# A change to a kernel

A Trainium2 kernel in Tile. Each change is traced through the code before it is run; then its result is given, and at the end why.

## The inputs

From the reference program:

~~~python
D_MODEL = 1024
BATCH = 1
SEQ = 128
DEPTH = 2
DEC_BATCH = 1
DEC_SEQ = 512
PAST_LEN = 128
GRID_W = 64
N_MOD = 9
D_FF = 2816
EPS = 1e-6
POOL_GROUPS = 4
POOL_GW = 64
POOL_W = POOL_GROUPS * POOL_GW
POOL_WINDOWS = (2, 4, 8, 16)
SGU_GROUPS = 4
SGU_GW = 64
SGU_W = SGU_GROUPS * SGU_GW
CHUNK = 128
MLA_HEADS = 8
QK_NOPE = 64
QK_ROPE = 32
V_HEAD = 64
Q_LORA = 256
KV_LORA = 128
MLA_W = MLA_HEADS * V_HEAD
ROPE_THETA = 10000.0
Q_BLOCK = 128
CONV_W = 256
CONV_K = 3
N_BRANCH = 4
IN_WIDTHS = (POOL_W, SGU_W, SGU_W, Q_LORA, KV_LORA, QK_ROPE, CONV_W, CONV_W, CONV_W)
IN_SPLITS = tuple(int(v) for v in np.cumsum(IN_WIDTHS)[:-1])
D_IN = int(sum(IN_WIDTHS))
kernel_name = 'hybrid_diffusion_parallel_mixer_step'
_drawn_inputs = setup_inputs
def setup_inputs(seed: int = 0) -> dict:
    key = jax.random.key(seed)
    ks = iter(jax.random.split(key, 40))
    def nrm(shape, scale):
        return jax.random.normal(next(ks), shape, jnp.float32) * scale
    def gain(shape):
        return 1.0 + nrm(shape, 0.02)
    D, L = D_MODEL, DEPTH
    return {
        'x_prompt': nrm((BATCH, SEQ, D), 1.0),
        'x_sample': nrm((DEC_BATCH, DEC_SEQ, D), 1.0),
        'cache_ckv': nrm((DEC_BATCH, DEPTH, PAST_LEN, KV_LORA), 1.0),
        'cache_krope': nrm((DEC_BATCH, DEPTH, PAST_LEN, QK_ROPE), 1.0),
        'c': nrm((DEC_BATCH, D), 1.0),
        'c_ctx': nrm((D,), 1.0),
        'w_mod': nrm((L, D, N_MOD * D), 0.5 * D ** -0.5),
        'b_mod': nrm((L, N_MOD * D), 0.01),
        'g_pre': gain((L, 3, D)),
        'g_post': gain((L, 3, D)),
        'w_ffn_gu': nrm((L, 2, D, 2 * D_FF), D ** -0.5),
        'w_ffn_dn': nrm((L, 2, D_FF, D), D_FF ** -0.5),
        'w_in': nrm((L, D, D_IN), D ** -0.5),
        'w_pool': nrm((L, POOL_GROUPS, POOL_GW, POOL_GW), POOL_GW ** -0.5),
        'pool_scale': gain((L, POOL_W)),
        'g_sgu': gain((L, SGU_W)),
        'w_sgu': nrm((L, SGU_GROUPS, CHUNK, CHUNK), CHUNK ** -0.5),
        'b_sgu': 1.0 + nrm((L, SGU_GROUPS, CHUNK), 0.01),
        'g_q': gain((L, Q_LORA)),
        'w_uq': nrm((L, Q_LORA, MLA_HEADS * (QK_NOPE + QK_ROPE)), Q_LORA ** -0.5),
        'g_kv': gain((L, KV_LORA)),
        'w_ukv': nrm((L, KV_LORA, MLA_HEADS * (QK_NOPE + V_HEAD)), KV_LORA ** -0.5),
        'conv_w': nrm((L, CONV_K, CONV_W), CONV_K ** -0.5),
        'w_br_pool': nrm((L, POOL_W, D), POOL_W ** -0.5),
        'w_br_sgu': nrm((L, SGU_W, D), SGU_W ** -0.5),
        'w_br_mla': nrm((L, MLA_W, D), MLA_W ** -0.5),
        'w_br_conv': nrm((L, CONV_W, D), CONV_W ** -0.5),
        'w_gate': nrm((L, D, N_BRANCH * D), D ** -0.5),
        'b_gate': nrm((L, N_BRANCH * D), 0.01),
        'w_o': nrm((L, D, D), D ** -0.5),
    }
def setup_inputs(seed=0):
    import zlib
    import numpy as np
    out = dict(_drawn_inputs(seed))
    spreads = {}
    factors = {'cache_ckv': 8.0,
     'cache_krope': 8.0,
     'b_mod': 2.977,
     'g_post': 5.329,
     'pool_scale': 8.0,
     'g_sgu': 8.0,
     'b_sgu': 8.0,
     'g_q': 8.0,
     'g_kv': 2.87,
     'b_gate': 8.0}
    for name, (base, spread) in spreads.items():
        noise = np.random.default_rng([zlib.crc32(name.encode()), seed]).standard_normal(out[name].shape)
        drawn = base * np.exp(spread * noise) if base else spread * noise
        out[name] = __import__('jax').numpy.asarray(drawn.astype(out[name].dtype))
    for name, factor in factors.items():
        out[name] = (out[name] * factor).astype(out[name].dtype)
    return out
~~~

## The kernel

This version passes the check below. Parts that the changes do not touch are left out, as marked.

~~~python
from contextlib import ExitStack
import numpy as np
import concourse.bass as bass
import concourse.tile as tile
from concourse import mybir
from concourse.masks import make_identity
F32 = mybir.dt.float32
F32R = mybir.dt.float32r
BF16 = mybir.dt.bfloat16
I32 = mybir.dt.int32
AF = mybir.ActivationFunctionType
ALU = mybir.AluOpType
AX = mybir.AxisListType
P = 128
DEPTH = 2
D = 1024
KC = 8
TP = 128
TS = 512
T = TP + TS
HW = T // 2
NJ = 22
PARTS = (8, 7, 7)
HEADS = 8
NK = TP + 128 + TS
EPS = 1e-6
SM_SCALE = 96.0 ** -0.5
PADW = 672
PO, SO = 8, 152
PTW = 5 * 256 + P
WN = 4 * NK + 2 * 1152 + 2 * PTW + T
Z_KV, Z_KR, Z_CQ, Z_ZP, Z_T, Z_C, Z_SQ = 0, T, 2 * T, 4 * T, 4 * T + 2 * PADW, 4 * T + 5 * PADW, 4 * T + 7 * PADW
LN2 = 0.6931471805599453
C_BMOD, C_GPRE, C_GPOST, C_BGATE = 0, 72, 96, 120
C_PSC, C_GSGU, C_GQ, C_GKV, C_CONV = 152, 154, 156, 158, 159
C_N = 165
IN_UNITS = ("ckv", "kr", "cq0", "cq1", "zp0", "zp1", "zc0", "zx0", "zb0",
            "zc1", "zx1", "zb1", "u0", "u1")
class Task:
    def __init__(self, name, fn, units=(), side=0, gen=(), lo="v"):
        self.name, self.fn, self.units, self.side, self.gen, self.lo = name, fn, units, side, gen, lo
class Kernel:
    def __init__(self, tc, ctx, a):
        self.tc, self.nc, self.ctx, self.a = tc, tc.nc, ctx, a
        self.n = 0
    def nm(self, s):
        self.n += 1
        return f"{s}_{self.n}"
    def setup(self):
        tc, nc, ctx, a = self.tc, self.nc, self.ctx, self.a
        pool = lambda name, bufs, **kw: ctx.enter_context(tc.tile_pool(name=name, bufs=bufs, **kw))
        self.const = pool("const", 1)
        self.slots = pool("slots", 1)
        self.wp = pool("wp", 3)
        self.tp = pool("tp", 4)
        self.psum = pool("psum", 4, space=bass.MemoryType.PSUM)
        self.dram = pool("dram", 1, space=bass.MemoryType.DRAM)
        c = self.const
        self.ones = c.tile([P, P], F32, name="ones")
        nc.vector.memset(self.ones, 1.0)
        self.ident = c.tile([P, P], F32, name="ident")
        make_identity(nc, self.ident)
        self.rsb = c.tile([P, 1], F32, name="rsb")
        nc.vector.memset(self.rsb, 0.5 * LN2 * (127.0 - 0.0430))
        self.par, self.mod, self.co = [], [], []
        for l in range(DEPTH):
            pt = c.tile([P, C_N], F32, name=f"par{l}")
            nc.scalar.dma_start(pt, a["params"][l])
            self.par.append(pt)
            self.mod.append(c.tile([P, 72, 2], F32, name=f"mod{l}"))
            self.co.append(c.tile([P, 6, KC, 2], F32, name=f"co{l}"))
        self.bg = c.tile([P, DEPTH, 32], F32, name="bg")
        for l in range(DEPTH):
            nc.vector.tensor_scalar_mul(self.bg[:, l, :], self.par[l][:, C_BGATE:C_BGATE + 32], 0.5)
        self.d_sc = self.dram.tile([P, 2, D], F32, name="d_sc")
        self.d_x = self.dram.tile([P, KC, T], F32, name="d_x")
        self.d_acc = self.dram.tile([KC, P, T], F32, name="d_acc")
    def ps(self):
        return self.psum.tile([P, 2, 512], F32, tag="ps", name=self.nm("ps"))
    def t3(self):
        return self.tp.tile([P, HW], F32, tag="t3", name=self.nm("t3"), bufs=5)
    def t6(self):
        return self.tp.tile([P, T], F32, tag="t6", name=self.nm("t6"), bufs=4)
    def s6(self):
        return self.tp.tile([P, T], F32, tag="s6", name=self.nm("s6"), bufs=3)
    def slot(self, s, dt):
        return self.slots.tile([P, KC, T], dt, tag=s, name=self.nm("slot" + s))
    def start_stream(self, tasks):
        self.plan = [(u, t.lo) for t in tasks for u in t.units]
        self.i_dma = self.i_split = self.i_get = 0
        self.raw, self.spl = {}, {}
    def unit_tile(self, w, dt, tag):
        if w > 256:
            return self.wp.tile([P, 1024], dt, tag=tag, name=self.nm(tag))[:, :w]
        return self.sp.tile([P, 256], dt, tag="s" + tag, name=self.nm("s" + tag), bufs=2 if tag == "raw" else 3)[:, :w]
    def advance(self, upto):
        nc = self.nc
        n = len(self.plan)
        while self.i_split < min(n, upto):
            while self.i_dma < min(n, self.i_split + 3):
                ap, _ = self.plan[self.i_dma]
                w = ap.shape[-1]
                if w <= 256 and self.sp is None:
                    break
                r = self.unit_tile(w, F32, "raw")
                nc.sync.dma_start(r, ap)
                self.raw[self.i_dma] = r
                self.i_dma += 1
            if self.i_split not in self.raw:
                return
            r = self.raw.pop(self.i_split)
            w = r.shape[-1]
            h = self.unit_tile(w, F32R, "wh")
            lo = self.unit_tile(w, F32R, "wl")
            self.split(h, lo, r, nc.gpsimd if self.plan[self.i_split][1] == "g" else nc.vector)
            self.spl[self.i_split] = (h, lo)
            self.i_split += 1
    def split(self, h, lo, src, eng=None):
        self.nc.scalar.copy(h, src)
        (eng or self.nc.vector).tensor_sub(lo, src, h.bitcast(F32))
    def run(self, tasks):
        self.start_stream(tasks)
        self.gens = {}
        self.sp = None
        for t in tasks:
            n = len(t.units)
            self.advance(self.i_get + n)
            ws = [self.spl.pop(self.i_get + k) for k in range(n)]
            self.i_get += n
            t.fn(*ws)
            if n:
                self.advance(self.i_get + 2)
            for _ in range(t.side):
                if self.side is not None:
                    next(self.side, None)
            for name, k in t.gen:
                for _ in range(k):
                    next(self.gens[name], None)
    def mm3(self, out, sts, mvs):
        nc = self.nc
        n = len(sts)
        for k in range(n):
            (sh, sl), (mh, ml) = sts[k], mvs[k]
            nc.tensor.matmul(out, sh, mh, start=(k == 0), stop=False)
            nc.tensor.matmul(out, sh, ml, start=False, stop=False)
            nc.tensor.matmul(out, sl, mh, start=False, stop=(k == n - 1))
    def proj(self, ps, w, nk, mv, halves=(0, 1), k0=0, first=True, last=True):
        wh, wl = w
        mh, ml = mv
        nc = self.nc
        for k in range(nk):
            ws = slice(k * P, (k + 1) * P)
            for i, (st, m) in enumerate(((wh, mh), (wh, ml), (wl, mh))):
                for hf in halves:
                    nc.tensor.matmul(ps[:, hf, :HW], st[:, ws], m[:, k0 + k, hf * HW:(hf + 1) * HW],
                                     start=(first and k == 0 and i == 0),
                                     stop=(last and k == nk - 1 and i == 2))
    def rsqrt(self, y, v, tmp):
        nc = self.nc
        nc.scalar.activation(y, v.bitcast(I32), AF.Exp, bias=self.rsb[:], scale=-0.5 * LN2 * 2.0 ** -23)
        for c in (1.5 + 1.67e-4, 1.5):
            nc.vector.scalar_tensor_tensor(tmp, y, -0.5, v, op0=ALU.mult, op1=ALU.mult)
            nc.vector.tensor_mul(tmp, tmp, y)
            nc.vector.scalar_tensor_tensor(y, tmp, c, y, op0=ALU.add, op1=ALU.mult)
    def rms_r(self, y, ssq, scale):
        nc = self.nc
        n = ssq.shape[-1]
        ps = self.ps()
        for i in range(n // HW):
            nc.tensor.matmul(ps[:, i, :HW], self.ones, ssq[:, i * HW:(i + 1) * HW], start=True, stop=True)
        v, tmp = (self.t3(), self.t3()) if n == HW else (self.t6(), self.t6())
        if n == HW:
            nc.vector.tensor_scalar(v, ps[:, 0, :HW], scale, EPS, op0=ALU.mult, op1=ALU.add)
        else:
            nc.vector.tensor_scalar(v.rearrange("p (a b) -> p a b", a=2), ps[:, :, :HW], scale, EPS,
                                    op0=ALU.mult, op1=ALU.add)
        self.rsqrt(y, v, tmp)
    def cond_silu(self):
        nc, a = self.nc, self.a
        sc = self.fp.tile([P, 2, D], F32, tag="sc", name=self.nm("sc"))
        self.sc = sc
        if self.sc_ready:
            nc.gpsimd.dma_start(sc, self.d_sc)
            return
        nc.scalar.dma_start(sc, a["cond"].partition_broadcast(P))
        th = self.fp.tile([P, 2 * D], F32, tag="th", name="th", bufs=1)
        th = th.rearrange("p (a b) -> p a b", a=2)
        nc.scalar.activation(th, sc, AF.Tanh, scale=0.5)
        nc.vector.tensor_scalar(th, th, 1.0, 0.5, op0=ALU.add, op1=ALU.mult)
        nc.vector.tensor_mul(sc, sc, th)
        nc.gpsimd.dma_start(self.d_sc, sc)
        self.sc_ready = True
    def mods(self, todo):
        nc, a = self.nc, self.a
        loads = {}
        def load(i):
            l, s, c = todo[i]
            wm = self.fp.tile([P, D], F32, tag="wm", name=self.nm("wm"), bufs=2)
            nc.gpsimd.dma_start(wm, a["w_mod"][l, s * KC + c])
            loads[i] = wm
        for i in range(len(todo)):
            if i == 0:
                load(0)
            if i + 1 < len(todo):
                load(i + 1)
            l, s, c = todo[i]
            wm = loads.pop(i)
            ch = s * KC + c
            for j in range(2):
                junk = self.fp.tile([P, D], BF16, tag="junk", name=self.nm("junk"), bufs=1)
                nc.vector.tensor_tensor_reduce(
                    junk, wm, self.sc[:, j, :], 1.0, self.par[l][:, C_BMOD + ch:C_BMOD + ch + 1],
                    ALU.mult, ALU.add, self.mod[l][:, ch, j:j + 1])
# ... lines 214 to 216 left out
    def section_done(self, l, s):
        nc = self.nc
        which, st = s % 3, s // 3
        m = self.mod[l][:, s * KC:(s + 1) * KC, :]
        if which == 1:
            g = self.par[l][:, C_GPRE + st * KC:C_GPRE + (st + 1) * KC]
            for j in range(2):
                nc.vector.scalar_tensor_tensor(self.co[l][:, st, :, j], m[:, :, j], 1.0, g,
                                               op0=ALU.add, op1=ALU.mult)
        elif which == 2:
            g = self.par[l][:, C_GPOST + st * KC:C_GPOST + (st + 1) * KC]
            for j in range(2):
                nc.vector.scalar_tensor_tensor(self.co[l][:, 3 + st, :, j], m[:, :, j],
                                               0.5 if st == 1 else 0.25, g,
                                               op0=ALU.mult, op1=ALU.mult)
    def segs(self, hf):
        return ((0, TP, 0), (TP, HW, 1)) if hf == 0 else ((HW, T, 1),)
    def chain(self, hf, post=None, pre=None, out=None):
        nc = self.nc
        s = slice(hf * HW, (hf + 1) * HW)
        if post is not None:
            l, st = post
            ge = self.co[l][:, 3 + st]
            r1 = self.R[:, s]
            self.rms_r(r1, self.ssq[:, s], 0.25 / D)
            yield
        if pre is not None:
            acc = self.acc[:, s]
        for c in range(KC):
            if post is not None:
                t = self.t3()
                nc.vector.tensor_mul(t, self.f[:, c, s], r1)
                for (b, e, cd) in self.segs(hf):
                    nc.vector.scalar_tensor_tensor(self.x[:, c, b:e], t[:, b - hf * HW:e - hf * HW],
                                                   ge[:, c, cd:cd + 1], self.x[:, c, b:e],
                                                   op0=ALU.mult, op1=ALU.add)
            if out is not None:
                nc.sync.dma_start(out[:, c, s], self.x[:, c, s])
            if pre is not None:
                if c == 0:
                    nc.scalar.activation(acc, self.x[:, c, s], AF.Square)
                else:
                    q = self.t3()
                    nc.scalar.activation(q, self.x[:, c, s], AF.Square)
                    nc.gpsimd.tensor_add(acc, acc, q)
            yield
        if pre is None:
            return
        l, st = pre
        r2 = self.R[:, s]
        self.rms_r(r2, acc, 1.0 / D)
        yield
        for c in range(KC):
            t = self.t3()
            h = self.t3()
            nc.vector.tensor_mul(t, self.x[:, c, s], r2)
            for (b, e, cd) in self.segs(hf):
                nc.scalar.activation(h[:, b - hf * HW:e - hf * HW], t[:, b - hf * HW:e - hf * HW],
                                     AF.Identity, bias=self.mod[l][:, 3 * st * KC + c, cd:cd + 1],
                                     scale=self.co[l][:, st, c, cd:cd + 1])
            self.split(self.hn[0][:, c, s], self.hn[1][:, c, s], h)
            yield
    def evac_branch(self, ps, c, hf, prev):
        nc = self.nc
        s = slice(hf * HW, (hf + 1) * HW)
        if prev:
            nc.vector.tensor_add(self.f[:, c, s], self.f[:, c, s], ps[:, hf, :HW])
        else:
            nc.scalar.copy(self.f[:, c, s], ps[:, hf, :HW])
        if c == 0:
            nc.scalar.activation(self.ssq[:, s], self.f[:, c, s], AF.Square)
        else:
            q = self.t3()
            nc.scalar.activation(q, self.f[:, c, s], AF.Square)
            nc.gpsimd.tensor_add(self.ssq[:, s], self.ssq[:, s], q)
    def boundary(self, prev, cur, post, pre):
        tasks = []
        def begin():
            prev["tail_begin"]()
            self.ssq, self.acc, self.R = self.s6(), self.s6(), self.s6()
            if pre is not None:
                if prev["hn"] is not None:
                    self.hn = prev["hn"]()
                else:
                    self.hn = (self.slot(self.hs[0], F32R), self.slot(self.hs[1], F32R))
            for hf in (0, 1):
                self.gens[hf] = self.chain(hf, post, pre, self.a["y"] if pre is None else None)
        def switch():
            prev["end"]()
            if pre is not None:
                self.h = self.hn
                cur["switch"]()
        def finish():
            for _ in self.gens[0]:
                pass
            if cur is not None:
                cur["begin"]()
        fst, snd = 1, 0
        tasks.append(Task("b_begin", begin))
        for c in range(KC):
            tasks.append(prev["tail"](c, fst))
        for c in range(KC):
            t = prev["tail"](c, snd)
            t.lo = "g" if c % 2 else "v"
            t.gen = ((fst, (1, 1, 1, 2, 2, 2, 1, 99)[c]),)
            tasks.append(t)
        tasks.append(Task("b_switch", switch))
        if cur is None:
            tasks.append(Task("b_fin", finish))
            return tasks
        for i, mk in enumerate(cur["head"]):
            t = mk(fst)
            t.lo = "g" if i % 2 else "v"
            t.gen = ((snd, (1, 3, 3, 2, 1, 99)[min(i, 5)]),)
            tasks.append(t)
        tasks.append(Task("b_fin", finish))
        for mk in cur["head"]:
            tasks.append(mk(snd))
        return tasks
    def ffn(self, l, st, mod_todo):
        a, nc = self.a, self.nc
        wg = a["w_gu"][2 * l + st // 2]
        wd = a["w_dn"][2 * l + st // 2]
        S = {}
        def begin():
            self.ph = ExitStack()
            self.fp = self.ph.enter_context(self.tc.tile_pool(name=self.nm("ffn"), bufs=1))
            self.side = None
            if mod_todo:
                self.cond_silu()
                self.side = self.mods(mod_todo)
            S["act"] = None
        def end():
            if self.side is not None:
                for _ in self.side:
                    pass
            self.side = None
            self.ph.close()
        def gate(j, jj, halves, side=0):
            def fn(w):
                if jj == 0 and S.get("part") != j:
                    S["part"] = j
                    S["act"] = [self.fp.tile([P, PARTS[0], T], F32R, tag=f"act{i}", name=self.nm("act"))
                                for i in range(2)]
                ps = self.ps()
                self.proj(ps, w, KC, self.h, halves)
                t = S["t", jj] = self.t6()
                for v, p in self.views(t, ps, halves):
                    nc.scalar.activation(v, p, AF.Tanh, scale=0.5)
                    nc.vector.scalar_tensor_tensor(v, v, 1.0, p, op0=ALU.add, op1=ALU.mult)
            return Task("gate", fn, (wg[j, 0],), side)
        def up(j, jj, halves, side=0):
            def fn(w):
                ps = self.ps()
                self.proj(ps, w, KC, self.h, halves)
                t = S["t", jj]
                for v, p in self.views(t, ps, halves):
                    nc.vector.tensor_mul(v, v, p)
                s = slice(halves[0] * HW, (halves[-1] + 1) * HW)
                self.split(S["act"][0][:, jj, s], S["act"][1][:, jj, s], t[:, s])
            return Task("up", fn, (wg[j, 1],), side)
        nhead = 3
        head = []
        for j in range(nhead):
            head.append(lambda hf, j=j: gate(j, j, (hf,)))
            head.append(lambda hf, j=j: up(j, j, (hf,)))
        mid = []
        j0 = 0
        for part, nj in enumerate(PARTS):
            for jj in range(nj):
                if j0 + jj >= nhead:
                    mid.append(gate(j0 + jj, jj, (0, 1), 1))
                    mid.append(up(j0 + jj, jj, (0, 1), 1))
            if part == len(PARTS) - 1:
                break
            for c in range(KC):
                def dn(w, c=c, part=part, nj=nj):
                    if c == 0 and part == 0:
                        self.f = self.slot(self.fs, F32)
                    ps = self.ps()
                    self.proj(ps, w, nj, S["act"])
                    fv = self.f[:, c, :].rearrange("p (a b) -> p a b", a=2)
                    if part == 0:
                        nc.scalar.copy(fv, ps[:, :, :HW])
                    else:
                        nc.vector.tensor_add(fv, fv, ps[:, :, :HW])
                mid.append(Task("down", dn, (wd[c][:, j0 * P:(j0 + nj) * P],), 1))
            j0 += nj
        def tail(c, hf):
            def fn(w):
                ps = self.ps()
                self.proj(ps, w, PARTS[-1], S["act"], (hf,))
                self.evac_branch(ps, c, hf, True)
            return Task("down2", fn, (wd[c][:, j0 * P:NJ * P],))
        return head, mid, tail, begin, end
    def views(self, t, ps, halves):
        if len(halves) == 2:
            return [(t.rearrange("p (a b) -> p a b", a=2), ps[:, :, :HW])]
        hf = halves[0]
        return [(t[:, hf * HW:(hf + 1) * HW], ps[:, hf, :HW])]
    def mixer(self, l):
        a, nc = self.a, self.nc
        par = self.par[l]
        iu = {n: a["w_in"][l, i] for i, n in enumerate(IN_UNITS)}
        M = {}
        dve, act, pool = nc.vector, nc.scalar, nc.gpsimd
        two = lambda t: t.rearrange("p (a b) -> p a b", a=2)
        def switch():
            self.ph = ExitStack()
            M["p"] = self.ph.enter_context(self.tc.tile_pool(name=self.nm("mix"), bufs=1))
            self.sp = M["p"]
            M["Z"] = M["p"].tile([P, WN], F32, tag="W", name=self.nm("Z"))
        def begin():
            pool.dma_start(self.d_x, self.x)
            sa = M["A"] = self.slots.tile([P, KC * T], F32, tag=self.xs, name=self.nm("sa"))
            M["cs"] = sa[:, KC * T - T:]
            pool.dma_start(M["cs"], a["rope"])
            M["att"] = sa[:, 2 * T + P:6 * T + P].rearrange("p (a t) -> p a t", a=4)
            sb = self.slots.tile([P, KC * T], F32R, tag=self.fs, name=self.nm("sb"))
            M["sb"] = sb
            M["cqn"] = [sb[:, i * 2 * T:(i + 1) * 2 * T].rearrange("p (a t) -> p a t", a=2) for i in range(2)]
            o = 4 * T
            M["ckvT"] = [sb[:, o + i * NK:o + (i + 1) * NK] for i in range(2)]
            for b in (0, 3):
                M["br", b] = [M["p"].tile([P, 2, T], F32R, tag=f"br{b}{i}", name=self.nm("br")) for i in range(2)]
            M["ck"], M["kr"] = sa[:, 0:NK], sa[:, NK:2 * NK]
            pool.dma_start(M["ck"][:, TP:TP + 128], a["c_ckv"][l])
            pool.dma_start(M["kr"][64:96, TP:TP + 128], a["c_kr"][l])
        def in_raw(name, o, hf):
            def fn(w):
                ps = self.ps()
                self.proj(ps, w, KC, self.h, (hf,))
                s = slice(hf * HW, (hf + 1) * HW)
                Z = M["Z"]
                act.copy(Z[:, o + s.start:o + s.stop], ps[:, hf, :HW])
                sq = {"ckv": 0, "cq0": T, "cq1": T}.get(name)
                if sq is not None:
                    d = Z[:, Z_SQ + sq + s.start:Z_SQ + sq + s.stop]
                    if name == "cq1":
                        q = self.t3()
                        act.activation(q, ps[:, hf, :HW], AF.Square)
                        pool.tensor_add(d, d, q)
                    else:
                        act.activation(d, ps[:, hf, :HW], AF.Square)
            return Task("in_" + name, fn, (iu[name],))
        def padded(buf, hf):
            if hf == 0:
                return ((slice(PO, PO + TP), slice(0, TP)), (slice(SO, SO + HW - TP), slice(TP, HW)))
            return ((slice(SO + HW - TP, SO + TS), slice(0, HW)),)
        def pads(x):
            pool.memset(x[:, 0:PO], 0.0)
            pool.memset(x[:, PO + TP:SO], 0.0)
            pool.memset(x[:, SO + TS:PADW], 0.0)
        def zp_buf(cc):
            return M["Z"][:, Z_ZP + cc * PADW:Z_ZP + (cc + 1) * PADW]
        def in_zp(cc, hf):
            def fn(w):
                ps = self.ps()
                self.proj(ps, w, KC, self.h, (hf,))
                x = zp_buf(cc)
                if hf == 1:
                    pads(x)
                for d, sl in padded(x, hf):
                    act.copy(x[:, d], ps[:, hf, sl])
            return Task("in_zp", fn, (iu[f"zp{cc}"],))
        head = [lambda hf: in_raw("ckv", Z_KV, hf), lambda hf: in_raw("kr", Z_KR, hf),
                lambda hf: in_raw("cq0", Z_CQ, hf), lambda hf: in_raw("cq1", Z_CQ + T, hf),
                lambda hf: in_zp(0, hf), lambda hf: in_zp(1, hf)]
        def norm_kv():
            Z = M["Z"]
# ... lines 487 to 489 left out
            for d, b, e in ((0, 0, TP), (TP + 128, TP, T)):
                dve.scalar_tensor_tensor(ck[:, d:d + e - b], Z[:, Z_KV + b:Z_KV + e], par[:, C_GKV:C_GKV + 1],
                                         r[:, b:e], op0=ALU.mult, op1=ALU.mult)
            self.split(M["ckvT"][0], M["ckvT"][1], ck)
            pool.dma_start(a["s_ckv"][l], ck[:, 0:TP])
            kr = M["kr"]
            rope(kr, Z[:, Z_KR:Z_KR + T], ((0, 0, TP), (TP + 128, TP, T)))
            pool.dma_start(a["s_kr"][l], kr[64:96, 0:TP])
        def norm_q():
            Z = M["Z"]
            r = self.t6()
            self.rms_r(r, Z[:, Z_SQ + T:Z_SQ + 2 * T], 1.0 / 256)
            for i in range(2):
                n = self.t6()
                dve.scalar_tensor_tensor(n, Z[:, Z_CQ + i * T:Z_CQ + (i + 1) * T], par[:, C_GQ + i:C_GQ + i + 1],
                                         r, op0=ALU.mult, op1=ALU.mult)
                self.split(M["cqn"][0][:, i, :], M["cqn"][1][:, i, :], n)
        def rope(dst, src, segs):
            t1, t2 = self.t6(), self.t6()
            cs = M["cs"]
            if len(src.shape) == 3:
                v = lambda x: x.rearrange("p (a b) -> p a b", a=2)
            else:
                v = lambda x: x
            dve.tensor_mul(v(t1)[64:96], src[96:128], v(cs)[96:128])
            dve.tensor_mul(v(t2)[64:96], src[64:96], v(cs)[64:96])
            for d, b, e in segs:
                pool.tensor_add(dst[64:96, d:d + e - b], t1[64:96, b:e], t2[64:96, b:e])
        def pooling(cc):
# ... lines 519 to 522 left out
            if cc == 0:
                pool.tensor_add(s2[64:128, 2:PADW - 1], s1[64:128, 1:PADW - 2], s1[64:128, 3:PADW])
            else:
                pool.tensor_add(s2[:, 2:PADW - 1], s1[:, 1:PADW - 2], s1[:, 3:PADW])
                pool.tensor_add(s1[:, 4:PADW - 3], s2[:, 2:PADW - 5], s2[:, 6:PADW - 1])
                pool.tensor_add(s2[64:128, 8:PADW - 7], s1[64:128, 4:PADW - 11], s1[64:128, 12:PADW - 3])
            lo, hi = PO, PADW - PO
            dve.tensor_mul(ic[0:64, lo:hi], s1[0:64, lo:hi], ic[0:64, lo:hi])
            dve.tensor_mul(ic[64:128, lo:hi], s2[64:128, lo:hi], ic[64:128, lo:hi])
            t = self.t6()
            for o, b, n in ((PO, 0, TP), (SO, TP, TS)):
                dve.tensor_sub(t[:, b:b + n], ic[:, o:o + n], x[:, o:o + n])
            self.split(M["br", 0][0][:, cc, :], M["br", 0][1][:, cc, :], t)
        def pool_out(cc):
            def fn(w):
                ps = self.ps()
                d = [M["br", 0][i][:, cc:cc + 1, :] for i in range(2)]
                self.proj(ps, [x[:, cc * P:(cc + 1) * P] for x in w], 1, d)
                t = self.t6()
                dve.tensor_scalar_mul(two(t), ps[:, :, :HW], par[:, C_PSC + cc:C_PSC + cc + 1])
                self.split(d[0][:, 0, :], d[1][:, 0, :], t)
            return Task("pool_out", fn, (a["w_pool"][l],))
        def conv_buf(i):
            return M["Z"][:, Z_C + i * PADW:Z_C + (i + 1) * PADW]
        def in_zc(w):
            ps = self.ps()
            self.proj(ps, w, KC, self.h)
            for hf in range(2):
                for d, sl in padded(None, hf):
                    act.copy(conv_buf(0)[:, d], ps[:, hf, sl])
        def in_zx(w, cc):
# ... lines 554 to 557 left out
            for hf in range(2):
                for d, sl in padded(None, hf):
                    dve.tensor_mul(x[:, d], z[:, d], ps[:, hf, sl])
            lo, hi = PO, PADW - PO
            y = z
            tap = lambda k: par[:, C_CONV + k * 2 + cc:C_CONV + k * 2 + cc + 1]
            dve.tensor_scalar_mul(y[:, lo:hi], x[:, lo - 1:hi - 1], tap(0))
            dve.scalar_tensor_tensor(y[:, lo:hi], x[:, lo:hi], tap(1), y[:, lo:hi], op0=ALU.mult, op1=ALU.add)
            dve.scalar_tensor_tensor(y[:, lo:hi], x[:, lo + 1:hi + 1], tap(2), y[:, lo:hi],
                                     op0=ALU.mult, op1=ALU.add)
        def in_zb(w, cc):
            ps = self.ps()
            self.proj(ps, w, KC, self.h)
            t = self.t6()
            for hf in range(2):
                for d, sl in padded(None, hf):
                    dve.tensor_mul(t[:, hf * HW + sl.start:hf * HW + sl.stop], conv_buf(0)[:, d], ps[:, hf, sl])
            self.split(M["br", 3][0][:, cc, :], M["br", 3][1][:, cc, :], t)
        def conv(cc):
            return [Task("in_zc", in_zc, (iu[f"zc{cc}"],)),
                    Task("in_zx", lambda w: in_zx(w, cc), (iu[f"zx{cc}"],)),
                    Task("in_zb", lambda w: in_zb(w, cc), (iu[f"zb{cc}"],))]
        def att_begin():
            W = M["p"].tile([P, WN], F32R, tag="W", name=self.nm("W"))
# ... lines 582 to 599 left out
        G = {}
        def gate(c, i):
            def fn(w):
                ps = self.ps()
                self.proj(ps, w, KC, self.h)
                G[c, i] = t = self.t6()
                act.activation(two(t), ps[:, :, :HW], AF.Tanh, scale=0.5,
                               bias=self.bg[:, l, i * KC + c:i * KC + c + 1])
            return Task("mgate", fn, (a["w_gate"][l, i, c],))
        def branch(c, i):
            def fn(*ws):
                b = self.ps()
                br = M["br", i]
                if len(ws) == 1:
                    self.proj(b, ws[0], 2, br)
                else:
                    self.proj(b, ws[0], 2, br, last=False)
                    self.proj(b, ws[1], 2, br, k0=2, first=False)
                t = G.pop((c, i))
                dve.scalar_tensor_tensor(two(t), two(t), 1.0, b[:, :, :HW], op0=ALU.add, op1=ALU.mult)
                if i == 0:
                    mg = M["mg"] = self.s6()
                    M["mt"] = t
                elif i == 3:
                    mg = M["mg"]
                    pool.tensor_add(mg, M["mt"], t)
                    pool.dma_start(self.d_acc[c], mg)
                elif i == 1:
                    mg = M["mg"] = M["acc"].pop(c)
                    pool.tensor_add(mg, mg, t)
                    load_acc(c + 2)
                else:
                    mg = M["mg"]
                    dve.tensor_add(mg, mg, t)
                    self.split(M["mh"][0][:, c, :], M["mh"][1][:, c, :], mg)
            o = {0: 0, 3: 256, 1: 512, 2: 768}[i]
            us = [a["w_br"][l, c][:, o:o + 256]]
# ... lines 637 to 639 left out
        def load_acc(c):
            if c < KC:
                M["acc"][c] = self.s6()
                nc.sync.dma_start(M["acc"][c], self.d_acc[c])
        def a_q(hp, e):
            def fn(w):
                ps = self.ps()
                self.proj(ps, w, 2, M["cqn"])
                qf = self.t6()
                act.copy(two(qf)[0:64], ps[0:64, :, :HW])
                rope(qf, ps[:, :, :HW], ((0, 0, T),))
                self.split(M["q"][0], M["q"][1], qf[0:96])
            return Task("a_q", fn, (a["w_att"][l, hp][:, e * 256:(e + 1) * 256],))
        def a_k(hp):
            def fn(w):
                wh, wl = w
                ps = self.ps()
                for hf in range(2):
                    s = slice(hf * NK // 2, (hf + 1) * NK // 2)
                    self.mm3(ps[:, hf, :NK // 2], [(wh, wl)], [(M["ckvT"][0][:, s], M["ckvT"][1][:, s])])
                for e in range(2):
                    src = ps[64 * e:64 * e + 64, :, :NK // 2]
                    khv, klv = (two(x)[0:64] for x in M["kt"][e])
                    act.copy(khv, src)
                    dve.tensor_sub(klv, src, khv.bitcast(F32))
            return Task("a_k", fn, (a["w_att"][l, hp][:, 512:640],))
        def a_v(hp):
            def fn(w):
                wh, wl = w
                for tl0, n in ((0, 4), (4, 2)):
                    ps = self.ps()
                    pv = ps.rearrange("p a (b c) -> p (a b) c", c=256)
                    for i in range(n):
                        s = slice((tl0 + i) * P, (tl0 + i + 1) * P)
                        self.mm3(pv[:, i, :P], [(M["ckvT"][0][:, s], M["ckvT"][1][:, s])], [(wh, wl)])
                    for e in range(2):
                        vh, vl = (x[:, tl0:tl0 + n, 128 * e:128 * e + 64] for x in M["v"])
                        src = pv[:, 0:n, 64 * e:64 * e + 64]
                        act.copy(vh, src)
                        dve.tensor_sub(vl, src, vh.bitcast(F32))
            return Task("a_v", fn, (a["w_att"][l, hp][:, 640:768],))
        def softmax(pt, sc, nb):
            mx = self.tp.tile([P, 3], F32, tag="mx", name=self.nm("mx"), bufs=4)
            dve.tensor_reduce(mx[:, 0:1], sc, AX.XY if nb > 1 else AX.X, ALU.max)
            dve.tensor_scalar_mul(mx[:, 0:1], mx[:, 0:1], -SM_SCALE)
            act.activation(two(pt) if nb > 1 else pt, sc, AF.Exp, bias=mx[:, 0:1], scale=SM_SCALE,
                           accum_out=mx[:, 1:2])
            dve.reciprocal(mx[:, 2:3], mx[:, 1:2])
            dve.tensor_scalar_mul(pt, pt, mx[:, 2:3])
        def pts(part):
            A = M["A"]
            return [A[:, 0:T], A[:, T:2 * T]] + ([A[:, 2 * T:2 * T + P]] if part == 0 else [])
        def a_score(hp, e, part):
            def fn():
                qh, ql = M["q"]
                kh, kl = M["kt"][e]
                pt = pts(part)
                for qi in range(2):
                    ps = self.ps()
                    b = TP + (2 * part + qi) * P
                    qs = slice(b, b + P)
                    for hf in range(2):
                        s = slice(TP + hf * HW, TP + (hf + 1) * HW)
                        self.mm3(ps[:, hf, :HW], [(qh[:, qs], ql[:, qs])], [(kh[:, s], kl[:, s])])
                    softmax(pt[qi], ps[:, :, :HW], 2)
                if part == 0:
                    ps = self.ps()
                    self.mm3(ps[:, 0, :TP], [(qh[:, :TP], ql[:, :TP])], [(kh[:, :TP], kl[:, :TP])])
                    softmax(pt[2], ps[:, 0, :TP], 1)
            return Task("a_score", fn)
        def a_tr(hp, e, part):
            def fn():
                pt = pts(part)
                pth, ptl = M["PT"]
                for j0, n in ((0, 3), (3, 2)):
                    ps = self.ps()
                    pv = ps.rearrange("p a b -> p (a b)")
                    for j in range(j0, j0 + n):
                        for qi in range(2):
                            o = (j - j0) * 256 + qi * P
                            nc.tensor.transpose(pv[:, o:o + P], pt[qi][:, j * P:(j + 1) * P], self.ident)
                    w = n * 256
                    if j0 and part == 0:
                        nc.tensor.transpose(pv[:, w:w + P], pt[2], self.ident)
                        w += P
                    b = j0 * 256
                    act.copy(pth[:, b:b + w], pv[:, :w])
                    dve.tensor_sub(ptl[:, b:b + w], pv[:, :w], pth[:, b:b + w].bitcast(F32))
            return Task("a_tr", fn)
        def a_pv(hp, e, part):
            def fn():
                pth, ptl = M["PT"]
                vh, vl = M["v"]
                vs = slice(64 * e, 64 * e + P)
                ps = self.ps()
                self.mm3(ps[:, 0, :256], [(vh[:, j + 1, vs], vl[:, j + 1, vs]) for j in range(5)],
                         [(pth[:, j * 256:(j + 1) * 256], ptl[:, j * 256:(j + 1) * 256]) for j in range(5)])
                rows = slice(64 * e, 64 * e + 64)
                b = TP + part * 256
                act.copy(M["att"][rows, hp, b:b + 256], ps[rows, 0, :256])
                if part == 0:
                    self.mm3(ps[:, 1, :P], [(vh[:, 0, vs], vl[:, 0, vs])],
                             [(pth[:, 1280:1280 + P], ptl[:, 1280:1280 + P])])
                    act.copy(M["att"][rows, hp, 0:TP], ps[rows, 1, :P])
            return Task("a_pv", fn)
        mid = conv(0)
        mid.insert(1, Task("norm_kv", norm_kv))
        mid.insert(1, Task("pooling", lambda: pooling(0)))
        mid.append(Task("norm_q", norm_q))
        c1 = conv(1)
        mid += [c1[0], pool_out(0), c1[1], Task("pooling", lambda: pooling(1)), c1[2], pool_out(1)]
        mid.append(Task("att_begin", att_begin))
        fill = []
# ... lines 753 to 760 left out
        for n, (hp, e, part) in enumerate(steps):
            f = fill[2 * n:2 * n + 2]
            mid += f[:1]
            mid.append(a_tr(hp, e, part))
            nxt = steps[n + 1] if n + 1 < len(steps) else None
            if nxt:
                mid.append(a_score(*nxt))
                if nxt[2] == 1 and nxt[1] == 1 and nxt[0] < 3:
                    mid.append(a_k(nxt[0] + 1))
            mid += f[1:]
            if nxt and nxt[2] == 1 and n + 2 < len(steps):
                mid.append(a_q(*steps[n + 2][:2]))
            mid.append(a_pv(hp, e, part))
            if e == 1 and part == 1 and hp < 3:
                mid.append(a_v(hp + 1))
        def in_u(w, cc):
            ps = self.ps()
            self.proj(ps, w, KC, self.h)
            act.copy(two(M["A"][:, cc * T:(cc + 1) * T]), ps[:, :, :HW])
        def att_end():
            W = M["p"].tile([P, WN], F32R, tag="W", name=self.nm("W"))
            M["br", 2] = [W[:, i * 4 * T:(i + 1) * 4 * T].rearrange("p (a t) -> p a t", a=4) for i in range(2)]
            o = 8 * T
            M["vn"] = [W[:, o + i * 1280:o + (i + 1) * 1280] for i in range(2)]
            for i in range(4):
                self.split(M["br", 2][0][:, i, :], M["br", 2][1][:, i, :], M["att"][:, i, :])
        def in_v(w0, w1):
            A = M["A"]
            v = A[:, 2 * T:2 * T + 1280]
            st = self.tp.tile([P, 3, 8], F32, tag="st", name=self.nm("st"), bufs=1)
            for tl0, n in ((0, 4), (4, 1)):
                ps = self.ps()
                pv = ps.rearrange("p a (b c) -> p (a b) c", c=256)
                for i in range(n):
                    s = slice((tl0 + i) * P, (tl0 + i + 1) * P)
                    ws = [(w[0][:, k * 256:(k + 1) * 256], w[1][:, k * 256:(k + 1) * 256])
                          for w in (w0, w1) for k in range(4)]
                    self.mm3(pv[:, i, :], [(self.h[0][:, k, s], self.h[1][:, k, s]) for k in range(KC)], ws)
                for i in range(n):
                    jk = self.t3()
                    act.activation(jk[:, :256], pv[:, i, :], AF.Square, accum_out=st[:, 0, tl0 + i:tl0 + i + 1])
                dve.tensor_copy(v[:, tl0 * 256:(tl0 + n) * 256], ps.rearrange("p a b -> p (a b)")[:, :n * 256])
            dve.tensor_scalar(st[:, 0, :5], st[:, 0, :5], 1.0 / 256, EPS, op0=ALU.mult, op1=ALU.add)
            self.rsqrt(st[:, 1, :5], st[:, 0, :5], st[:, 2, :5])
            for i in range(5):
                dve.tensor_scalar_mul(v[:, i * 256:(i + 1) * 256], v[:, i * 256:(i + 1) * 256], st[:, 1, i:i + 1])
            self.split(M["vn"][0], M["vn"][1], v)
        def sgu(w):
            wh, wl = w
            bt = self.t3()[:, :256].rearrange("p (a b) -> p a b", a=2)
            for g in range(4):
# ... lines 812 to 817 left out
            for cc in range(2):
                p0 = self.ps()
                pv0 = p0.rearrange("p a (b c) -> p (a b) c", c=256)
                ws = slice(cc * 256, (cc + 1) * 256)
                for i in range(5):
                    o = pv0[:, i, :] if i < 4 else pv1[:, cc, :]
                    vs = slice(i * 256 + cc * P, i * 256 + (cc + 1) * P)
                    self.mm3(o, [(vh[:, vs], vl[:, vs])], [(wh[:, ws], wl[:, ws])])
                for e in range(2):
                    r = slice(64 * e, 64 * e + 64)
# ... lines 828 to 833 left out
            M["br", 1] = [M["p"].tile([P, 2, T], F32R, tag=f"br0{i}", name=self.nm("br")) for i in range(2)]
            for cc in range(2):
                s = slice(cc * T, (cc + 1) * T)
                dve.tensor_mul(b[:, s], b[:, s], M["A"][:, s])
                self.split(M["br", 1][0][:, cc, :], M["br", 1][1][:, cc, :], b[:, s])
        def merge_begin():
            M["mh"] = [self.slot(self.xs, F32R), self.slot(self.fs, F32R)]
            M["acc"] = {}
            load_acc(0)
            load_acc(1)
        mid.append(Task("att_end", att_end))
        mid += [Task("in_u", lambda w: in_u(w, 0), (iu["u0"],)), Task("in_u", lambda w: in_u(w, 1), (iu["u1"],))]
        mid.append(Task("in_v", in_v, (a["w_v"][l, 0], a["w_v"][l, 1])))
        mid.append(gate(0, 1))
# ... lines 848 to 853 left out
        def tail_begin():
            self.f = self.slot(self.hs[0], F32)
            self.x = self.slot(self.hs[1], F32)
            pool.dma_start(self.x, self.d_x)
            xs, fs, hs = self.xs, self.fs, self.hs
            self.fs, self.xs, self.hs = hs[0], hs[1], (xs, fs)
        def tail(c, hf):
            def fn(w):
                ps = self.ps()
                self.proj(ps, w, KC, M["mh"], (hf,))
                self.evac_branch(ps, c, hf, False)
            return Task("w_o", fn, (a["w_o"][l, c],))
        def end():
            self.sp = None
            self.ph.close()
        return dict(head=head, mid=mid, tail=tail, switch=switch, begin=begin, tail_begin=tail_begin,
                    end=end, M=M)
    def build(self):
# ... lines 872 to 875 left out
        for c in range(KC):
            nc.sync.dma_start(self.x[:, c, :], a["x"][:, c, :])
        self.sc_ready = False
        self.side = None
        def start():
            ph = ExitStack()
            self.fp = ph.enter_context(self.tc.tile_pool(name="st", bufs=1))
# ... lines 883 to 891 left out
            ph.close()
        sec = lambda l, r: [(l, s, c) for s in r for c in range(KC)]
        todo = {(0, 0): sec(0, range(2, 9)), (0, 2): sec(1, range(0, 5)), (1, 0): sec(1, range(5, 9)), (1, 2): []}
        nop = lambda: None
        tasks = [Task("start", start)]
# ... lines 897 to 919 left out
def body(tc, a):
    with ExitStack() as ctx:
        with tc.manual_schedule():
            Kernel(tc, ctx, a).build()
def _rope_table():
# ... lines 925 to 927 left out
    col = np.tile(np.arange(64), rows).astype(f32)
# ... lines 929 to 939 left out
def _icnt_table():
    t = np.zeros((2, P, PADW), np.float32)
    for g, w in enumerate((2, 4, 8, 16)):
        for o, n in ((PO, TP), (SO, TS)):
            i = np.arange(n)
            cnt = np.clip(i + w - w // 2, 0, n) - np.clip(i - w // 2, 0, n)
            t[g // 2, (g % 2) * 64:(g % 2) * 64 + 64, o:o + n] = (1.0 / cnt).astype(np.float32)
    return t
def _swap32(w):
    return np.concatenate([w[..., 8:16], w[..., 0:8], w[..., 24:32], w[..., 16:24]], axis=-1)
def _units(w, m=P):
    k, n = w.shape
    return w.reshape(k // P, P, n // m, m).transpose(2, 1, 0, 3).reshape(n // m, P, k // P * m)
def _feat(v):
    return v.reshape(-1, P).T
# ... lines 955 to 1007 left out
OUTS = {"y": (P, KC, T), "s_ckv": (DEPTH, P, TP), "s_kr": (DEPTH, 32, TP)}
def kernel(**inputs):
# ... lines 1010 to 1013 left out
    for name, v in layout(inputs).items():
        arrays["in_" + name] = v
        aps[name] = nc.dram_tensor("in_" + name, v.shape, mybir.dt.from_np(v.dtype), kind="ExternalInput").ap()
    for name, shape in OUTS.items():
        aps[name] = nc.dram_tensor("out_" + name, shape, F32, kind="ExternalOutput").ap()
# ... lines 1019 to 1026 left out
~~~

## The check

Each version is built for the chip and then run in the instruction-level simulator with its race detector on. The run must end, and the outputs must be finite and agree with the reference within bounds. A version can fail by a data race, a semaphore race, a deadlock, NaN or inf, wrong values, a read of memory that it has not written, or a refusal by the build. The simulator fills memory that was never written with NaN and refuses most reads of bytes that still belong to an earlier tile. Tile gives a tile its slot at its first write; tiles of one tag take their slots in the order in which the code first writes them, while other ready work may be reordered; a deadlock over slots is found when the kernel is built.

## Change 1, to the kernel above

~~~diff
--- before.py
+++ after.py
@@ -85,51 +85,54 @@
         return self.tp.tile([P, T], F32, tag="s6", name=self.nm("s6"), bufs=3)
     def slot(self, s, dt):
         return self.slots.tile([P, KC, T], dt, tag=s, name=self.nm("slot" + s))
-    def start_stream(self, tasks):
-        self.plan = [(u, t.lo) for t in tasks for u in t.units]
-        self.i_dma = self.i_split = self.i_get = 0
-        self.raw, self.spl = {}, {}
-    def unit_tile(self, w, dt, tag):
-        if w > 256:
-            return self.wp.tile([P, 1024], dt, tag=tag, name=self.nm(tag))[:, :w]
-        return self.sp.tile([P, 256], dt, tag="s" + tag, name=self.nm("s" + tag), bufs=2 if tag == "raw" else 3)[:, :w]
-    def advance(self, upto):
+    def unit_tile(self, small, w, dt, tag):
+        if small:
+            return self.sp.tile([P, 256], dt, tag="s" + tag, name=self.nm("s" + tag),
+                                bufs=2 if tag == "raw" else 3)[:, :w]
+        return self.wp.tile([P, 1024], dt, tag=tag, name=self.nm(tag))[:, :w]
+    def advance(self, small, upto):
         nc = self.nc
-        n = len(self.plan)
-        while self.i_split < min(n, upto):
-            while self.i_dma < min(n, self.i_split + 3):
-                ap, _ = self.plan[self.i_dma]
-                w = ap.shape[-1]
-                if w <= 256 and self.sp is None:
-                    break
-                r = self.unit_tile(w, F32, "raw")
+        st = self.streams[small]
+        plan = st["plan"]
+        n = st["limit"]
+        if small and self.sp is None:
+            return
+        while st["split"] < min(n, upto):
+            while st["dma"] < min(n, st["split"] + (2 if small else 3)):
+                ap = plan[st["dma"]][0]
+                r = self.unit_tile(small, ap.shape[-1], F32, "raw")
                 nc.sync.dma_start(r, ap)
-                self.raw[self.i_dma] = r
-                self.i_dma += 1
-            if self.i_split not in self.raw:
-                return
-            r = self.raw.pop(self.i_split)
+                st["raw"].append(r)
+                st["dma"] += 1
+            r = st["raw"].pop(0)
             w = r.shape[-1]
-            h = self.unit_tile(w, F32R, "wh")
-            lo = self.unit_tile(w, F32R, "wl")
-            self.split(h, lo, r, nc.gpsimd if self.plan[self.i_split][1] == "g" else nc.vector)
-            self.spl[self.i_split] = (h, lo)
-            self.i_split += 1
+            h = self.unit_tile(small, w, F32R, "wh")
+            lo = self.unit_tile(small, w, F32R, "wl")
+            self.split(h, lo, r, nc.gpsimd if plan[st["split"]][1] == "g" else nc.vector)
+            st["out"].append((h, lo))
+            st["split"] += 1
     def split(self, h, lo, src, eng=None):
         self.nc.scalar.copy(h, src)
         (eng or self.nc.vector).tensor_sub(lo, src, h.bitcast(F32))
     def run(self, tasks):
-        self.start_stream(tasks)
+        small = lambda u: u.shape[-1] <= 256
+        self.streams = [dict(plan=[(u, t.lo) for t in tasks for u in t.units if small(u) == k],
+                             dma=0, split=0, get=0, raw=[], out=[]) for k in (False, True)]
+        for st in self.streams:
+            st["limit"] = len(st["plan"])
         self.gens = {}
         self.sp = None
         for t in tasks:
-            n = len(t.units)
-            self.advance(self.i_get + n)
-            ws = [self.spl.pop(self.i_get + k) for k in range(n)]
-            self.i_get += n
+            ws = []
+            for u in t.units:
+                st = self.streams[small(u)]
+                st["get"] += 1
+                self.advance(small(u), st["get"])
+                ws.append(st["out"].pop(0))
             t.fn(*ws)
-            if n:
-                self.advance(self.i_get + 2)
+            if t.units:
+                for k in (True, False):
+                    self.advance(k, self.streams[k]["get"] + 2)
             for _ in range(t.side):
                 if self.side is not None:
                     next(self.side, None)
@@ -425,6 +428,7 @@
             self.ph = ExitStack()
             M["p"] = self.ph.enter_context(self.tc.tile_pool(name=self.nm("mix"), bufs=1))
             self.sp = M["p"]
+            self.streams[True]["limit"] = len(self.streams[True]["plan"]) * (l + 1) // DEPTH
             M["Z"] = M["p"].tile([P, WN], F32, tag="W", name=self.nm("Z"))
         def begin():
             pool.dma_start(self.d_x, self.x)
~~~

### Trace

1. The diff, hunk by hunk.
 - `start_stream` goes; `self.plan`, `i_dma`, `i_split`, `i_get`, `raw`, `spl` become two dicts in `self.streams`, index 0 for wide units and index 1 for units of width at most 256.
 - `unit_tile(small, w, dt, tag)` keeps the tags: `raw`/`wh`/`wl` in `wp` (3 slots each), `sraw` (2), `swh`/`swl` (3) in the mixer pool.
 - `advance(small, upto)` fills and splits one stream, with DMA lookahead 2 for small and 3 for wide, bounded by `st["limit"]`.
 - `run` builds the streams, takes each unit from its own stream, then advances both to `get + 2`.
 - `switch` sets the small limit to `len(plan) * (l + 1) // DEPTH`. No PSUM bank or handwritten semaphore changes.

2. Indexing. `for k in (False, True)` puts wide units at index 0 and small at 1, so `self.streams[small(u)]`, `self.streams[True]` and `self.advance(True, ...)` agree. Plan order within a kind is task order. `st["raw"]` and `st["out"]` are appended and popped at the front in that order. A task `branch(c, 2)` takes its units in the order of `for u in t.units`, so `ws[0]` and `ws[1]` keep their meaning. Each weight reaches its own task.

3. Wide slots, first trips. The first wide task sets `get = 1` and calls `advance(False, 1)`: with `split = 0` the inner loop issues DMAs 0, 1, 2 into three `raw` slots. Raw 0 is popped and split into `wh`/`wl` 0; `split = 1`. After `t.fn`, `advance(False, 3)` issues DMA 3, whose slot is that of raw 0, already read by the split emitted before it; split 1 follows, then DMA 4 and split 2. Outstanding: `wh` 1 and 2, raw 3 and 4. Unit 0's matmuls have been emitted, so `wh` 3 can take that slot at the next round. At the end `min(n, ...)` stops both loops. No wide allocation needs a reader that comes later in the code.

4. Two wide units in one task: `in_v` takes `w_v` 0 and 1. Both were split after the preceding unit task (`get + 2`), so the calls inside the `for u` loop make nothing new. After its matmuls, two further `wh` are made: four tiles over three slots, and the fourth waits for the first unit's matmuls, already emitted. That wait points backward and closes.

5. Small slots. On the first call with `sp` set, `get = 0`, so `upto = 2`. Trip one: DMAs 0, 1 fill both `sraw` slots; split 0 makes `swh` 0. Trip two: DMA 2 reuses raw 0's slot after split 0; split 1 makes `swh` 1. Two of three `swh` slots are held until `pool_out`. A middle trip, `branch(c, 2)` with two units, finds both split already; after its `proj` calls two more are made, one of them in a slot whose matmuls are emitted. The old code looked three ahead with two `sraw` slots; the new limit of 2 matches the slots exactly.

6. Can a small unit be wanted while `self.sp` is None, so that `st["out"].pop(0)` meets an empty list? Small units by the printed slices: `w_att` (256, 128), `w_br` (256), and `w_pool`, sliced to two blocks of 128. All their tasks are in the mixer's `mid`, after `b_switch` has run `cur["switch"]()`, which sets `self.sp`. The FFN slices are 1024 or 896 columns through `wd[c][:, ...]`; gate and up are contracted over `KC` blocks of 128, so 1024; `w_o`, `w_gate` and the input units likewise. The unit for `sgu` is indexed up to `2 * 256 = 512` columns, so it is wide. The pop is never empty on the printed tasks.

7. Does layer 0 prefetch layer 1's small units into a pool that is then closed? Per layer: 2 `pool_out`, 8 `a_q`, 4 `a_k`, 4 `a_v`, 8 branches each for i = 0, 1, 3, and 8 of i = 2 with two units: 2 + 8 + 4 + 4 + 24 + 16 = 58. The plan has 116, so the limit is 116 * 1 // 2 = 58 for `l = 0` and 116 for `l = 1`. Part of the `fill` and merge lists is left out, but both layers use one builder, so halving holds. At unit 58 both loops stop: no dangling DMA and no tile outliving the pool. `end` then sets `self.sp = None`, and `advance` returns until the next `switch`. The initial limit of the whole plan is harmless for the same reason.

8. The earliest new write: after the first head task of the mixer, sync loads `sraw` into memory where the FFN pool stood. Is that memory still read? `prev["end"]()` drains the side generator and closes that pool in `b_switch`, after every `down2` task has been emitted; `Z` is placed in the same new pool and is written just before by `act.copy`. The wait for the old readers is Tile's, and those readers precede it. No later instruction is needed to free it.

9. The sync queue also carries `load_acc`. At `branch(c, 1)` it loads `c + 2` into `s6`, with three slots: `acc[c]`, `acc[c + 1]`, and the slot of `c - 1`, last read by the split in `branch(c - 1, 2)`. Some merge order is left out, but for their slots the weight DMAs ahead of it in the queue wait on splits emitted earlier (steps 3, 5), and those on earlier matmuls. Moving weight loads earlier makes no cycle with `load_acc`.

10. Engines and space. `nc.scalar.copy` and the `gpsimd` or `vector` `tensor_sub` touch only SBUF tiles, as the Trainium skill's GPSIMD page requires of that engine, which cannot reach PSUM. Tags, tile sizes and `bufs` are unaltered, so the pool totals do not grow. `t.lo` is set while the task list is built, before `run` reads it into the plan. `h` is still written before `h.bitcast(F32)` is read.

11. Left out: the bulk of `build`, which could call the removed `start_stream`; the printed caller is `run` alone. PSUM tiles come from `ps()` in task order exactly as before, and arithmetic is the same split and three products.

12. Weighing: no fault followed from any step. The riskiest new access is the early load of small weights into the mixer pool and possibly past its life; `st["limit"]` of 58 with the `self.sp is None` return closes it, and the lookahead of 2 matches the two `sraw` slots. The forecast is that the version passes.

Verdict before the run: it passes the check (chance of passing: 88 in 100).

### Result

The version passed the check.

## Why change 1 passed

A near version deadlocked:

~~~text
DeadlockException: Deadlock detected!
Tile raw_1580_11242 (needed by I-11243, InstDMACopy from kernel.py::104) is waiting for a slot of tag 'raw' of pool 'wp' (bufs=3); all of that tag's slots are held by raw_1538_11053, raw_1563_11143, raw_1570_11189.
If the tiles on a line above must be live at the same time, raise bufs= for their tag or give some of them another tag.
  line 1020, in kernel: with tile.TileContext(nc) as tc:
~~~

From that version to this one:

~~~diff
--- before.py
+++ after.py
@@ -95,5 +95,5 @@
         st = self.streams[small]
         plan = st["plan"]
-        n = len(plan)
+        n = st["limit"]
         if small and self.sp is None:
             return
@@ -119,4 +119,6 @@
         self.streams = [dict(plan=[(u, t.lo) for t in tasks for u in t.units if small(u) == k],
                              dma=0, split=0, get=0, raw=[], out=[]) for k in (False, True)]
+        for st in self.streams:
+            st["limit"] = len(st["plan"])
         self.gens = {}
         self.sp = None
@@ -427,4 +429,5 @@
             M["p"] = self.ph.enter_context(self.tc.tile_pool(name=self.nm("mix"), bufs=1))
             self.sp = M["p"]
+            self.streams[True]["limit"] = len(self.streams[True]["plan"]) * (l + 1) // DEPTH
             M["Z"] = M["p"].tile([P, WN], F32, tag="W", name=self.nm("Z"))
         def begin():
~~~

The easiest place to break was the end of layer 0's mixer. By the trace's count each layer has 58 small units. After layer 0's last one, `get` is 58 and the loop aims at `get + 2`, which is 60. Bounded by `len(plan)`, it would split units 58 and 59 and load unit 60: two `swh`, two `swl` and one `sraw` in layer 0's mixer pool. Their readers come only in layer 1's mixer, after `end` has closed that pool and the next FFN has taken a new one.

The line `self.streams[True]["limit"] = len(self.streams[True]["plan"]) * (l + 1) // DEPTH`, read as `n = st["limit"]`, stops both loops at 58.

The near version lacked exactly this and ended in `DeadlockException`. The message names only the last link: `raw_1580_11242` waits, with all three `raw` slots of `wp` held. Likely the next FFN's tiles waited for the closed pool's space, held by tiles read only later; its matmuls stalled, so the `wh` and then the `raw` slots stayed occupied.

The rule comes from the code and the message: under `tc.manual_schedule()`, a slot or space must not depend on a reader emitted after the instruction that needs it, where that reader depends, directly or not, on that instruction or is queued behind it on its engine.

The trace in hindsight. The forecast was right. Step 7 decided it: it asked whether layer 0 prefetches layer 1's small units into a pool that is then closed, and closed this with the limit. Recounted, 2 + 8 + 4 + 4 + 24 + 16 is 58, and 116 * 1 // 2 is 58. Step 3's slots (raw 3 and 4, `wh` 1 and 2) and step 5's two `sraw` slots recount correctly.

Steps 7 and 9 rest partly on the left-out `fill` and merge lists, step 6 on unit shapes from `layout`, and step 11 on the left-out part of `build`. The pass settles these doubts for the check. It says nothing of a run on the chip, which is not run.

To carry over. When a prefetch stream is split so that one part allocates from a pool reopened per layer, bound its lookahead by that layer's share of the plan. Check at the last unit that no loaded or split tile has its first reader after the pool is closed.
